# A change to a kernel

A Trainium2 kernel in raw Bass. Each change is traced through the code before it is run; then its result is given, and at the end why.

## The inputs

From the reference program:

~~~python
D_MODEL = 1024
BATCH = 1
SEQ = 256
DEPTH = 1
HEAD_DIM = 64
SB_HEADS = 8
MB_HEADS = 8
SB_WIDTH = SB_HEADS * HEAD_DIM
MB_WIDTH = MB_HEADS * HEAD_DIM
SB_QBLOCK = 128
MB_BLOCK = 256
MB_TOPK = 3
MB_QCHUNK = 64
REL_BUCKETS = 32
REL_MAX_DIST = 128
IN_WIDTH = 3 * SB_WIDTH + 3 * MB_WIDTH + 2 * D_MODEL
N_EXPERTS = 64
N_GROUPS = 8
TOPK_GROUPS = 4
TOPK_EXPERTS = 8
EXPERT_FF = 256
SHARED_FF = 256
ROUTED_SCALE = 2.5
MOE_ROW_BLOCK = 256
N_MOD = 6
EPS = 1e-6
NEG = -1e30
GRID_W = 64
NEG_INF = -1e30
NA_HEADS = 8
NA_HEAD_DIM = 64
NA_WIN_H = 8
NA_WIN_W = 16
NA_QBLOCK_W = 16
NA_BAND_W = NA_QBLOCK_W + NA_WIN_W
NA_WIDTH = NA_HEADS * NA_HEAD_DIM
MLA_HEADS = 8
MLA_QK_NOPE = 64
MLA_QK_ROPE = 32
MLA_V_DIM = 64
MLA_Q_LORA = 256
MLA_KV_LORA = 128
MLA_QBLOCK = 128
MLA_WIDTH = MLA_HEADS * MLA_V_DIM
ROPE_THETA = 10000.0
MIX_WIDTH = NA_WIDTH + MLA_WIDTH
D_IN = 3 * NA_WIDTH + MLA_Q_LORA + MLA_KV_LORA + MLA_QK_ROPE
D_FF = 2816
_drawn_inputs = setup_inputs
def setup_inputs(seed=0):
    out = dict(first_inputs(seed))
    for name, value in second_inputs(seed + 1).items():
        if name != "x":
            out[name + "_2"] = value
    return out
def setup_inputs(seed=0):
    import zlib
    import numpy as np
    out = dict(_drawn_inputs(seed))
    spreads = {}
    factors = {'mla_q_norm_g_2': 2.843, 'ffn2_post_g_2': 3.271}
    for name, (base, spread) in spreads.items():
        noise = np.random.default_rng([zlib.crc32(name.encode()), seed]).standard_normal(out[name].shape)
        drawn = base * np.exp(spread * noise) if base else spread * noise
        out[name] = __import__('jax').numpy.asarray(drawn.astype(out[name].dtype))
    for name, factor in factors.items():
        out[name] = (out[name] * factor).astype(out[name].dtype)
    return out
~~~

## The kernel

This version passes the check below. Parts that the changes do not touch are left out, as marked.

~~~python
import math
from contextlib import ExitStack
import concourse.bass as bass
import numpy as np
from concourse import mybir
ALU = mybir.AluOpType
ACT = mybir.ActivationFunctionType
F32 = mybir.dt.float32
F32R = mybir.dt.float32r
BF16 = mybir.dt.bfloat16
AX = mybir.AxisListType.X
P = 128
T = 256
TB = T // P
D = 1024
DC = D // P
HD = 64
NH = 8
E = 64
NGRP = 8
FF = 256
D_FF = 2816
EPS = 1e-6
BIG = 1e30
QW = 768
KVW = 1024
SMALL = 416
UNIT = 2048
N_WIN, N_FF = 10, D_FF // FF
ADA_COLS, ADA_ROUNDS = 4 * 512, 3
G_WIN = 0
G_WB = G_WIN + N_WIN
G_WO = G_WB + 2
# ... lines 34 to 41 stand in the diff
N_PAIR = (E + SPARE) // 2
C_ID, C_TRI, C_MASK, C_MIN, C_NA, C_COS, C_SIN, C_IOTA, C_END = 0, 128, 256, 384, 512, 576, 608, 640, 768
BX = 384
# ... lines 45 to 47 left out
def build(nc, a, out):
    ctx = ExitStack()
    with ctx:
# ... lines 51 to 54 left out
        raw_g = sb("raw_g", [P, 2, 2 * UNIT])
        raw_d = sb("raw_d", [P, 2, UNIT])
        g_hi = sb("g_hi", [P, 2, UNIT], F32R)
        g_lo = sb("g_lo", [P, 2, UNIT], F32R)
        d_hi = sb("d_hi", [P, UNIT], F32R)
        d_lo = sb("d_lo", [P, UNIT], F32R)
        ring_end = nc.sbuf_base
        xt_hi = sb("xt_hi", [P, DC, T], F32R)
        xt_lo = sb("xt_lo", [P, DC, T], F32R)
# ... lines 64 to 69 left out
        att = sb("att", [P, 3072])
# ... lines 71 to 79 left out
        def lay(base, end, dt, *wanted):
            made = []
            for name, shape in wanted:
                made.append(nc.alloc_sbuf_tensor_at(name, shape, dt, offset=base))
                base += (4 * int(np.prod(shape[1:])) + 31) // 32 * 32
            assert base <= end
            return made
# ... lines 87 to 107 left out
        def area(kib, n):
            return arena[:, int(kib * K):int(kib * K) + n]
# ... lines 110 to 134 left out
        outg = area(12, D)
# ... lines 136 to 139 left out
        v2 = area(8, TB * 512).rearrange("p (b n) -> p b n", b=TB)
        small = area(18, TB * SMALL).rearrange("p (b n) -> p b n", b=TB)
        qT2 = area(28, 4 * T).rearrange("p (m t) -> p m t", m=4)
        kT2 = area(32, 4 * T).rearrange("p (m t) -> p m t", m=4)
# ... lines 144 to 163 stand in the diff
        def slot(j, k):
            return 4 * (j - FIRST) + k if j >= FIRST else -1
# ... lines 166 to 176 left out
        def of_pair(t, hp):
            first = pair_heads(hp)[0]
# ... lines 179 to 186 left out
        def bank(i):
            return ps[i // 2][:, i % 2, :]
        ident = con[:, C_ID:C_ID + P]
# ... lines 190 to 205 left out
        M, OV = Stream("m_"), Stream("o_")
# ... lines 207 to 217 left out
        ev_a, ev_v = sem("ev_a"), sem("ev_v")
# ... lines 219 to 222 left out
        s_ps, s_max, s_exp, s_pt, s_ptc, s_o, s_fin = (sem("s_ps"), sem("s_max"), sem("s_exp"),
                                                       sem("s_pt"), sem("s_ptc"), sem("s_o"), sem("s_fin"))
        ot_ps, ot_hi, ot_lo = sem("ot_ps"), sem("ot_hi"), sem("ot_lo")
# ... lines 226 to 237 left out
        cn_ready, cn_ps, cn_hi, cn_lo = sem("cn_ready"), sem("cn_ps"), sem("cn_hi"), sem("cn_lo")
        na_ready, roped, mt_ps, mt_ev_a, mt_ev_v = (sem("na_ready"), sem("roped"), sem("mt_ps"),
                                                    sem("mt_ev_a"), sem("mt_ev_v"))
        s_out = sem("s_out")
        mla_ps = sem("mla_ps")
# ... lines 243 to 245 left out
        def raw_gated(g, u):
            return raw_g[:, g % 2, :].rearrange("p (g c n) -> p c g n", g=2, c=DC)[:, 4 * u:4 * u + 4, :, :]
        def dense_w(buf, u, c4, lo, n):
# ... lines 249 to 257 stand in the diff
        tok = [t[:, :, :].rearrange("p c t -> p (c t)").rearrange("p (b c n) -> p b c n", b=TB, c=DC)
               for t in (xt_hi, xt_lo)]
# ... lines 260 to 273 left out
        def turns(eng, n, first=0, by=2, rest=3, ahead=0):
# ... lines 275 to 284 left out
        def _(sp):
# ... lines 286 to 290 left out
            def load_dense(g, src, width=512, chunks=DC):
                half = chunks // 2
                for u in range(2):
                    free_g(g, u=u if dense_before(g) else 1)
                    dst = raw_dense(g, u)[:, 0:half * width].rearrange("p (c n) -> p c n", c=half)
                    sp.dma_start(dst, src[:, u * half:(u + 1) * half, :]).then_inc(M.landed_g[g % 2][u], 16)
# ... lines 297 to 440 left out
            def na_tables():
                sp.wait_ge(in_["nw"], 16)
                sp.wait_ge(summed, N_PAIR)
                for b in range(TB):
                    for rl in range(2):
                        for r in range(4):
                            off = (3 + r - 2 * b - rl) * P + 63
                            sp.dma_start(na_bias[b][rl * 64:(rl + 1) * 64, :, r * 64:(r + 1) * 64],
                                         bass.AP(n_dram.tensor, off, [[NH * NR - 1, 64], [NR, NH], [1, 64]]))\
# ... lines 450 to 469 stand in the diff
            gated_stream(M, G_FF2, D_FF2, N_FF, *ff_stream(a["ffn2_w_gu_2"][0], a["ffn2_w_down_2"][0]))
# ... lines 471 to 525 left out
        def _(act):
# ... lines 527 to 539 left out
            def split_hi(g, u, gated_tile=False, it=None, cols=UNIT, S=M, by=2):
                for half in ((0, 1) if gated_tile and u == 0 else () if gated_tile else (u,)):
                    act.wait_ge(S.landed_g[g % 2][half], at(16 * (g // 2 + 1), it, 8 * by))
                if g:
                    act.wait_ge(S.used_g, at(2 * g + u - 1, it, 2 * by))
                if gated_tile:
                    dst = g_hi[:, u, :].rearrange("p (c g n) -> p c g n", c=4, g=2)
                    act.activation(dst, raw_gated(g, u), ACT.Copy).then_inc(S.hi_g, 1)
                else:
                    act.activation(g_hi[:, u, 0:cols], raw_dense(g, u)[:, 0:cols], ACT.Copy).then_inc(S.hi_g, 1)
# ... lines 550 to 553 left out
            def squares(k, srcs, after, count, scratch):
                for i, src in enumerate(srcs):
                    act.wait_ge(after, count if isinstance(count, int) else count[i])
                    ins = act.activation(scratch(i), src, ACT.Square, accum_out=st[:, 16 + i:17 + i])
                ins.then_inc(ss_a, 1)
# ... lines 559 to 602 left out
            def sparse_phase():
# ... lines 604 to 611 left out
                def rows_down(s, it=None):
                    for m in range(2):
                        act.wait_ge(y_ps, at(4 * s + 2 * m + 2, it, 16))
                        act.activation(y_hi[:, m * 512:(m + 1) * 512], bank(5 + m), ACT.Copy).then_inc(y_a, 1)
                def pick_t(s, it=None):
                    act.wait_ge(w_row, at(s + 1, it, 4))
                    act.activation(pickT[:, s % 2, :], bank(6)[:, 0:T], ACT.Copy).then_inc(pt_sb, 1)
# ... lines 619 to 637 left out
                    body(s, it)
# ... lines 639 to 645 stand in the diff
                    ins = act.activation(s_buf[n % 2][:, j, :], s_buf[n % 2][:, j, :], ACT.Exp,
                                         bias=st[:, 32 + col:33 + col], accum_out=st[:, 40 + col:41 + col])
# ... lines 648 to 662 stand in the diff
            act.wait_ge(ada_bc, 4)
            act.activation(shift1, ps[0][:, :, :].rearrange("p a n -> p (a n)"), ACT.Copy).then_inc(ada_ev, 1)
# ... lines 665 to 668 left out
            def win_out(j):
                act.wait_ge(M.used_g, 2 * (G_WIN + j) + 2)
                src = bank(WIN_BANKS[j][0])
                if j in (0, 1, 3, 4):
                    dst = (qT, kT)[j % 3][j // 3][:, 0:2, :].rearrange("p m t -> p (m t)")
                    act.activation(dst, src, ACT.Copy, scale=0.125 if j % 3 == 0 else 1.0).then_inc(ev_a, 1)
                elif j in (2, 5):
                    act.wait_ge(h_ready, 2)
                    act.activation(v_tok[:, 0, (j // 3) * 512:(j // 3 + 1) * 512], src, ACT.Copy).then_inc(ev_a, 1)
                else:
                    act.wait_ge(in_["n1"], 16)
                    act.activation(sig[:, 0, (j - 6) * 512:(j - 5) * 512], src, ACT.Copy).then_inc(ev_a, 1)
            def sb_copy_scores(g):
                for i in range(2):
                    act.wait_ge(sb_z, 2 * g + i + 1)
                    act.activation(of_group(z_sb, g)[:, i * 384:(i + 1) * 384], bank(2 * (g % 2) + i)[:, 0:384],
                                   ACT.Copy).then_inc(sb_zc, 1)
# ... lines 686 to 772 left out
            act.activation(w_rt_hl[0], w_rt, ACT.Copy).then_inc(rt_whi, 1)
# ... lines 774 to 780 left out
            act.wait_ge(M.used_g, 2 * G_SH + 2)
# ... lines 782 to 792 left out
            squares(3, [x[:, b, :] for b in range(TB)], x_ready, (5, 6), lambda i: h[:, i, :])
            split_hi(G_FF1, 1, True)
            transposed(3)
# ... lines 796 to 810 stand in the diff
                else:
                    act.activation(small[:, 0, :], src[:, 0:SMALL], ACT.Copy).then_inc(ev_a, 1)
            def mla_done(u, b):
                if b:
                    act.wait_ge(M.used_g, 2 * G_MLA + u + 1)
                else:
                    act.wait_ge(mla_ps, u + 1)
# ... lines 818 to 880 stand in the diff
                    2 * (G_WO2 + 1) + 2, lambda i: h[:, i, :])
            split_hi(G_FF2, 0, True)
            squares(10, [x[:, b, :] for b in range(TB)], x_ready, (9, 10), lambda i: h[:, i, :])
# ... lines 884 to 889 left out
        def _(dve):
# ... lines 891 to 895 left out
            def split_lo(g, u, gated_tile=False, it=None, cols=UNIT, S=M, by=2):
                dve.wait_ge(S.hi_g, at(2 * g + u + 1, it, 2 * by))
                if gated_tile:
                    hi, lo = (t[:, u, :].rearrange("p (c g n) -> p c g n", c=4, g=2) for t in (g_hi, g_lo))
                    raw = raw_gated(g, u)
                else:
                    hi, lo, raw = g_hi[:, u, 0:cols], g_lo[:, u, 0:cols], raw_dense(g, u)[:, 0:cols]
                dve.tensor_tensor(lo, raw, hi.bitcast(F32), ALU.subtract).then_inc(S.lo_g, 1)
# ... lines 904 to 910 left out
            def scaled(dst, src, i, gain):
                return dve.scalar_tensor_tensor(out=dst, in0=src, scalar=st[:, 28 + i:29 + i], in1=gain,
                                                op0=ALU.mult, op1=ALU.mult)
# ... lines 914 to 968 left out
            def sparse_phase():
# ... lines 970 to 1004 left out
                def rows_down(s, it=None):
                    for m in range(2):
                        dve.wait_ge(y_a, at(2 * s + m + 1, it, 8))
                        hi, lo = (t[:, m * 512:(m + 1) * 512] for t in (y_hi, y_lo))
                        dve.tensor_tensor(lo, bank(5 + m), hi.bitcast(F32), ALU.subtract).then_inc(y_v, 1)
# ... lines 1010 to 1029 left out
                    body(s, it)
                rows_down(N_PAIR - 1)
# ... lines 1032 to 1042 stand in the diff
                    link(dve.tensor_tensor(s, z, na_bias[i % 2][:, first:second + 1:2, :], ALU.add))
                else:
                    link(dve.tensor_scalar(s, z, 96.0 ** -0.5, None, ALU.mult))
                dve.reduce_max(st[:, 32 + 2 * (n % 4):34 + 2 * (n % 4)], s, AX, negate=True).then_inc(s_max, 1)
            def sm_finish(n):
                i = n % 8
# ... lines 1049 to 1064 stand in the diff
            dve.tensor_copy(t_bias, bank(0)[0:NH, 0:BX]).then_inc(tb_sb, 1)
            def ada_sum(r):
# ... lines 1067 to 1071 left out
                if r == 2:
                    dve.wait_ge(in_["g2r"], 32)
                    link(ins)
                    half = mod_rows[0:2 * 32, :]
# ... lines 1076 to 1297 left out
            for b in range(TB):
                scaled(x[:, b, :], x[:, b, :], b, final_g).then_inc(x_ready, 1)
            def normed(k, gain):
                roots(k)
                for b in range(TB):
                    scaled(h[:, b, :], x[:, b, :], b, gain).then_inc(h_ready, 1)
# ... lines 1304 to 1310 left out
            split_lo(G_FF1, 0, True)
            normed(3, pre1)
# ... lines 1313 to 1326 stand in the diff
                else:
# ... lines 1328 to 1336 stand in the diff
                return (con[:, c + 16 * b:c + 16 * b + 16] for c in (C_COS, C_SIN))
# ... lines 1338 to 1344 stand in the diff
                q1, q2 = q3[:, :, 64:80], q3[:, :, 80:96]
                dve.tensor_tensor(tmp[0], q1, wide(cos), ALU.mult)
# ... lines 1347 to 1350 left out
                dve.tensor_tensor(q2, tmp[2], tmp[3], ALU.add).then_inc(roped, 1)
            def rope_key(b):
# ... lines 1353 to 1360 stand in the diff
                link(dve.tensor_tensor(t16[3], k1, sin, ALU.mult))
                dve.tensor_tensor(k3[:, :, 64:80], wide(t16[0]), wide(t16[1]), ALU.subtract)
                dve.tensor_tensor(k3[:, :, 80:96], wide(t16[2]), wide(t16[3]), ALU.add).then_inc(roped, 1)
# ... lines 1364 to 1435 stand in the diff
            split_lo(G_WO2 + 1, 1)
            add_normed(9, 2, mixpost, 1.0)
# ... lines 1438 to 1444 left out
        def _(pe):
            PASSES = ((0, 0), (0, 1), (1, 0))
# ... lines 1447 to 1454 left out
            def fresh(k, b, u):
                if k is not None:
                    pe.wait_ge(M.xt_lo, 4 * k + 2 * b + u + 1)
            def rows(out_, b, cs, w, n, start, stop, src=(xt_hi, xt_lo)):
                last = None
                for i, c in enumerate(cs):
                    for k, (s, m) in enumerate(PASSES):
                        last = pe.matmul(out_, src[s][:, c, b * P:(b + 1) * P], w((g_hi, g_lo)[m], i),
                                         start=start and i == 0 and k == 0,
                                         stop=stop and i == len(cs) - 1 and k == 2, skip_group_check=True)
                return last
            def ada_chunks(first, count):
                for i in range(first, first + count):
# ... lines 1468 to 1474 left out
                    for j in range(4):
                        pe.matmul(bank(1 if i < DC else 4)[32 * j:32 * j + 32, :], c_bc[:, i % DC, :],
                                  ada_chunk(i)[:, j * 512:(j + 1) * 512], start=i % DC == 0, stop=i % DC == DC - 1,
                                  skip_group_check=True).then_inc(ada_used, 1)
# ... lines 1479 to 1487 left out
            def dense(g, banks, n=512, k=None, between=None, after=None):
                for u in range(2):
                    pe.wait_ge(M.lo_g, 2 * g + u + 1)
                    for b in range(TB):
                        fresh(k, b, u)
                        last = rows(bank(banks[b])[:, 0:n], b, range(4 * u, 4 * u + 4),
                                    lambda t, i: t[:, u, i * n:(i + 1) * n], n, u == 0, u == 1)
                        if b == 0 and between:
                            between(u)
# ... lines 1497 to 1516 stand in the diff
                pe.wait_ge(S.lo_g, at(2 * g + u + 1, it, 4))
# ... lines 1518 to 1523 left out
                last.then_inc(S.used_g, 1)
# ... lines 1525 to 1563 left out
            def sparse_phase():
# ... lines 1565 to 1664 left out
                    body(s, it)
# ... lines 1666 to 1676 stand in the diff
                        lhsT, rhs = qTm[0:96, hd, b * P:(b + 1) * P], kTm[0:96, hd, :]
                    last = pe.matmul(bank(n % 2)[:, j * T:(j + 1) * T], lhsT, rhs, start=True, stop=True)
# ... lines 1679 to 1688 stand in the diff
                        last = pe.transpose(bank(2)[:, o:o + P], s_buf[n % 2][:, j, c * P:(c + 1) * P], ident)
# ... lines 1690 to 1702 stand in the diff
            def latents_t():
                pe.wait_ge(cn_ready, 1)
                for q in range(2):
                    for c in range(2 * q, min(2 * q + 2, 3)):
                        for b in range(TB):
                            o = ((c % 2) * TB + b) * P
# ... lines 1709 to 1719 stand in the diff
                for j in range(2):
# ... lines 1721 to 1727 stand in the diff
                for q in range(2):
# ... lines 1729 to 1736 stand in the diff
                if p % 4 == 0:
                    pe.wait_ge(M.lo_g, 2 * (G_WO2 + k) + u + 1)
                    pe.wait_ge(ot_lo, 2 + 2 * k + u + 1)
                last = rows(bank(4 + 2 * b + n), b, (4 * k + 2 * u, 4 * k + 2 * u + 1),
                            lambda w, i: w[:, u, i * D + n * 512:i * D + (n + 1) * 512], 512,
# ... lines 1742 to 1772 stand in the diff
            pe.matmul(bank(0)[0:NH, 0:BX], relb_in, bucket_in, start=True, stop=True).then_inc(tb_ps, 1)
# ... lines 1774 to 1779 left out
            pe.wait_ge(M.xt_lo, 4)
# ... lines 1781 to 1872 left out
                def between(u):
                    attend(slot(j, 2 * u))
                    if j and u == 0:
                        pe.wait_ge(ev_a, EV_A[G_WIN + j - 1])
                def after(u):
                    ada_at(j, u)
                    attend(slot(j, 2 * u + 1))
# ... lines 1880 to 1932 left out
            def over():
                pe.wait_ge(h_again, 1)
                transposes(0, OV, 4)
                pe.wait_ge(OV.xt_lo, 4)
# ... lines 1937 to 1941 left out
            pe.wait_ge(M.xt_lo, 16)
            zero_sums()
# ... lines 1944 to 1978 stand in the diff
            transposes(5)
            pe.wait_ge(M.xt_lo, 24)
            zero_sums()
            gated_phase("ff2")
def distance_buckets():
# ... lines 1984 to 1988 left out
    rows = np.zeros((33, BX), np.float32)
    rows[bucket, np.arange(BX)] = dist >= 0
    rows[32] = np.where(dist >= 0, 0.0, -BIG)
# ... lines 1992 to 2001 left out
    first = np.clip(c - 8, 0, 48)[:, None]
# ... lines 2003 to 2031 left out
~~~

## The check

Each version is built for the chip and then run in the instruction-level simulator with its race detector on. The run must end, and the outputs must be finite and agree with the reference within bounds. A version can fail by a data race, a semaphore race, a deadlock, NaN or inf, wrong values, a read of memory that it has not written, or a refusal by the build. The simulator fills memory that was never written with NaN and refuses most reads of bytes that still belong to an earlier tile.

## Change 1, to the kernel above

~~~diff
--- before.py
+++ after.py
@@ -34,8 +34,8 @@
 G_SH = G_WO + 2
 G_FF1 = G_SH + 1
 G_WIN2 = G_FF1 + N_FF
-G_MLA = G_WIN2 + 4
-G_WO2 = G_MLA + 1
+G_MLA = G_WIN2 + 2
+G_WO2 = G_WIN2 + 5
 G_FF2 = G_WO2 + 2
 D_SH, D_FF1, D_FF2 = 0, 1, 1 + N_FF
 ROWS, SPARE = 64, 4
@@ -144,20 +144,19 @@
         q_tok = area(36, TB * QW).rearrange("p (b n) -> p b n", b=TB)
         kv_tok = area(42, TB * KVW).rearrange("p (b n) -> p b n", b=TB)
         k_full = raw_d[:, 0, 0:TB * QW].rearrange("p (b n) -> p b n", b=TB)
-        qTm = area(0, NH * T).rearrange("p (h t) -> p h t", h=NH)
-        kTm = att[:, 1024:3072].rearrange("p (h t) -> p h t", h=NH)
+        qTm, kTm = lay(ring_end - 4 * 2 * UNIT, ring_end, F32, ("qTm", [P, NH, T]), ("kTm", [P, NH, T]))
         rope_t = raw_d[:, 1, 0:4 * TB * NH * 16].rearrange("p (i b n) -> p i b n", i=4, b=TB)
         norm_tmp = raw_d[:, 1, 1024:2048]
+        rope_k = raw_d[:, 0, TB * QW:TB * QW + 4 * TB * 16].rearrange("p (i b n) -> p i b n", i=4, b=TB)
         cn_hl = [t[:, 0:3 * T].rearrange("p (c t) -> p c t", c=3) for t in (d_hi, d_lo)]
-        W_K, W_Q, W_SMALL, W_V = range(G_WIN2, G_WIN2 + 4)
-        WIN2_COLS = ((512, 512), (0, 512), (1536, SMALL), (1024, 512))
-        NA_FIRST, MLA_FIRST, END_SLOT = 5, 16, 26
+        W_SMALL, W_Q, W_K, W_V = G_WIN2, G_WIN2 + 1, G_MLA + 1, G_MLA + 2
+        WIN2_COLS = {W_SMALL: (1536, SMALL), W_Q: (0, 512), W_K: (512, 512), W_V: (1024, 512)}
+        WIN2_BANK = {W_SMALL: 4, W_Q: 6, W_K: 4, W_V: 6}
+        UKV_BANKS, UQ_BANKS = ((4, 5), (0, 1)), ((2, 3), (6, 7))
         def kv_parts(b, i):
-            src = bank(4 + 2 * b + i).rearrange("p (h n) -> p h n", h=4)
+            src = bank(UKV_BANKS[b][i]).rearrange("p (h n) -> p h n", h=4)
             return ((k_full[:, b, i * 384:(i + 1) * 384].rearrange("p (h n) -> p h n", h=4)[:, :, 0:64], src[:, :, 0:64]),
                     (kv_tok[:, b, i * 512:(i + 1) * 512].rearrange("p (h n) -> p h n", h=4)[:, :, 64:128], src[:, :, 64:128]))
-        def slot2(j, k):
-            return 4 * (j - 2) + k
         SB_OUT = (0, 2, 0, 2)
         FIRST = 3
         WIN_BANKS = [(5 + 2 * j % 3, 5 + (2 * j + 1) % 3) for j in range(N_WIN)]
@@ -249,9 +248,9 @@
             return buf[:, u, c4 * 512 + lo:c4 * 512 + lo + n]
         EV_A, EV_V = {}, {}
         n_a = n_v = 0
-        for g in [*range(G_WIN, G_WIN + N_WIN), *range(G_WIN2, G_WIN2 + 4)]:
-            n_a += 1
-            n_v += 1
+        for g in [*range(G_WIN, G_WIN + N_WIN), W_SMALL, W_Q, G_MLA, W_K, W_V]:
+            n_a += 8 if g == G_MLA else 1
+            n_v += 4 if g == G_MLA else 1
             EV_A[g], EV_V[g] = n_a, n_v
         PHASES = {"sh": (M, G_SH, D_SH, 0, 1), "over": (OV, 0, 0, 0, E), "ff1": (M, G_FF1, D_FF1, 1, N_FF),
                   "ff2": (M, G_FF2, D_FF2, 1 + N_FF, N_FF)}
@@ -450,20 +449,25 @@
                                 .then_inc(in_["nb"], 16)
             gated_stream(M, G_FF1, D_FF1, N_FF, *ff_stream(a["ffn1_w_gu_2"][0], a["ffn1_w_down_2"][0]), na_tables)
             w_in2 = a["w_in_2"][0].rearrange("(p c) n -> p c n", c=DC)
-            for t, (lo, w) in enumerate(WIN2_COLS):
-                load_dense(G_WIN2 + t, w_in2[:, :, lo:lo + w], w)
+            def load_win2(g):
+                lo, w = WIN2_COLS[g]
+                load_dense(g, w_in2[:, :, lo:lo + w], w)
+            load_win2(W_SMALL)
+            load_win2(W_Q)
             for i, n in enumerate(("na_out_norm_g_2", "mla_out_norm_g_2")):
                 sp.dma_start(outg[:, i * 512:(i + 1) * 512], a[n].to_broadcast([P, 512])).then_inc(in_["outg"], 16)
             sp.dma_start(qn_g, a["mla_q_norm_g_2"].to_broadcast([P, 256])).then_inc(in_["outg"], 16)
             sp.dma_start(kvn_g, a["mla_kv_norm_g_2"].to_broadcast([P, 128])).then_inc(in_["outg"], 16)
             g = G_MLA
             free_g(g)
-            sp.dma_start(raw_g[:, g % 2, 0:2 * QW].rearrange("p (c n) -> p c n", c=2),
-                         a["mla_w_uq_2"][0].rearrange("(c p) n -> p c n", p=P)).then_inc(M.landed_g[g % 2][0], 16)
-            sp.dma_start(raw_g[:, g % 2, UNIT:UNIT + KVW], a["mla_w_ukv_2"][0]).then_inc(M.landed_g[g % 2][1], 16)
+            sp.dma_start(raw_g[:, g % 2, 0:KVW], a["mla_w_ukv_2"][0]).then_inc(M.landed_g[g % 2][0], 16)
+            sp.dma_start(raw_g[:, g % 2, UNIT:UNIT + 2 * QW].rearrange("p (c n) -> p c n", c=2),
+                         a["mla_w_uq_2"][0].rearrange("(c p) n -> p c n", p=P)).then_inc(M.landed_g[g % 2][1], 16)
+            load_win2(W_K)
+            load_win2(W_V)
             w_out2 = a["w_out_2"][0].rearrange("(c p) n -> p c n", p=P)
             for i in range(2):
-                load_dense(G_WO2 + i, w_out2[:, 4 * i:4 * i + 4, :], D, 4)
+                load_dense(G_WO2 + i, w_out2[:, 4 * (1 - i):4 * (1 - i) + 4, :], D, 4)
             sp.wait_ge(s_fin, 24)
             sp.dma_start(pre2, a["ffn2_pre_g_2"].to_broadcast([P, D])).then_inc(in_["ff2g"], 16)
             sp.dma_start(post2, a["ffn2_post_g_2"].to_broadcast([P, D])).then_inc(in_["ff2g"], 16)
@@ -639,7 +643,7 @@
                 rows_down(N_PAIR - 1)
             def sm_exp(n):
                 act.wait_ge(s_max, n + 1)
-                if n % 8 >= 4:
+                if n >= 12:
                     act.wait_ge(s_fin, n - 3)
                 for j in range(2):
                     col = 2 * (n % 4) + j
@@ -648,15 +652,14 @@
                 ins.then_inc(s_exp, 1)
             def sm_copy_weights(n):
                 act.wait_ge(s_pt, n + 1)
-                if n % 8 >= 2:
+                if n >= 10:
                     act.wait_ge(s_o, n - 1)
                 act.activation(pT_sb(1, n), bank(2), ACT.Copy).then_inc(s_ptc, 1)
             def attend2(s):
-                for k, first in ((1, NA_FIRST), (2, MLA_FIRST)):
-                    if 0 <= s - first - 2 < 8:
-                        sm_copy_weights(8 * k + s - first - 2)
-                    if 0 <= s - first - 1 < 8:
-                        sm_exp(8 * k + s - first - 1)
+                if 0 <= s - 2 < 16:
+                    sm_copy_weights(8 + s - 2)
+                if 0 <= s - 1 < 16:
+                    sm_exp(8 + s - 1)
             act.wait_ge(in_["c"], 16)
             act.activation(c_sil, c_col, ACT.Silu).then_inc(c_silu, 1)
             squares(0, [x[:, b, :] for b in range(TB)], in_["x"], 16, lambda i: h[:, i, :])
@@ -796,15 +799,15 @@
             gated_phase("ff1", 2)
             squares(4, [ps[b][:, :, :].rearrange("p a n -> p (a n)") for b in range(TB)], M.used_d, D_FF1 + N_FF + 1,
                     lambda i: h[:, i, :])
-            split_hi(G_WIN2, 0)
+            split_hi(W_SMALL, 0, cols=4 * SMALL)
             squares(5, [x[:, b, :] for b in range(TB)], x_ready, (7, 8), lambda i: h[:, i, :])
-            split_hi(G_WIN2, 1)
+            split_hi(W_SMALL, 1, cols=4 * SMALL)
             transposed(4)
             def win2_out(g):
                 act.wait_ge(M.used_g, 2 * g + 2)
-                src = bank(4 + 2 * ((g - G_WIN2) % 2))
+                src = bank(WIN2_BANK[g])
                 if g in (W_K, W_Q):
-                    dst = (kT2, qT2)[g - W_K][:, 0:2, :].rearrange("p m t -> p (m t)")
+                    dst = (kT2 if g == W_K else qT2)[:, 0:2, :].rearrange("p m t -> p (m t)")
                     act.activation(dst, src, ACT.Copy, scale=0.125 if g == W_Q else 1.0).then_inc(ev_a, 1)
                 elif g == W_V:
                     act.activation(v2[:, 0, :], src, ACT.Copy).then_inc(ev_a, 1)
@@ -818,63 +821,58 @@
             def mla_weights_t(q):
                 act.wait_ge(mt_ps, q + 1)
                 dst = (qTm, kTm)[q // 4][0:96, (q % 4) * 2:(q % 4) * 2 + 2, :].rearrange("p h t -> p (h t)")
-                act.activation(dst, bank(4 + q % 4)[0:96, :], ACT.Copy).then_inc(mt_ev_a, 1)
+                act.activation(dst, bank(q % 4)[0:96, :], ACT.Copy).then_inc(mt_ev_a, 1)
             def mixed_t(k):
                 for q in range(2):
                     act.wait_ge(ot_ps, 2 + 2 * k + q + 1)
                     act.activation(xt_hi[:, 4 * k + 2 * q:4 * k + 2 * q + 2, :].rearrange("p c t -> p (c t)"),
-                                   bank((2, 0)[k] + q), ACT.Copy).then_inc(ot_hi, 1)
+                                   bank((4, 0)[k] + q), ACT.Copy).then_inc(ot_hi, 1)
             split_hi(W_Q, 0)
-            win2_out(W_K)
+            win2_out(W_SMALL)
             split_hi(W_Q, 1)
-            split_hi(W_SMALL, 0, cols=4 * SMALL)
-            win2_out(W_Q)
-            split_hi(W_SMALL, 1, cols=4 * SMALL)
-            split_hi(W_V, 0)
-            win2_out(W_SMALL)
-            split_hi(W_V, 1)
             act.wait_ge(ev_a, EV_A[W_SMALL])
             srcs = [small[:, b, lo:hi] for b in range(TB) for lo, hi in ((0, 256), (256, 384))]
             squares(6, srcs, ev_v, EV_V[W_SMALL], lambda i: norm_tmp[:, i * 256:i * 256 + srcs[i].shape[-1]])
-            split_hi(G_MLA, 0, cols=2 * QW)
-            attend2(6)
+            split_hi(G_MLA, 0, cols=KVW)
             for q in range(2):
                 act.wait_ge(cn_ps, q + 1)
                 w = 2 if q == 0 else 1
                 act.activation(cn_hl[0][:, 2 * q:2 * q + w, :].rearrange("p c t -> p (c t)"), bank(4 + q)[:, 0:w * T],
                                ACT.Copy).then_inc(cn_hi, 1)
-            attend2(7)
-            win2_out(W_V)
-            attend2(8)
-            split_hi(G_MLA, 1, cols=KVW)
+            split_hi(G_MLA, 1, cols=2 * QW)
+            win2_out(W_Q)
             for b in range(TB):
                 mla_done(0, b)
-                for i in range(2):
-                    act.activation(q_tok[:, b, i * 384:(i + 1) * 384], bank(4 + 2 * b + i)[:, 0:384], ACT.Copy)\
-                        .then_inc(ev_a, 1)
-                attend2(9 + b)
-            split_hi(G_WO2, 0)
+                if b:
+                    split_hi(W_K, 0)
+                for dst, src in kv_parts(b, 0):
+                    act.activation(dst, src, ACT.Copy).then_inc(ev_a, 1)
             for b in range(TB):
                 mla_done(1, b)
-                for dst, src in kv_parts(b, 0):
-                    act.activation(dst, src, ACT.Copy).then_inc(ev_a, 1)
-                attend2(11 + b)
-            split_hi(G_WO2, 1)
-            attend2(13)
-            mla_weights_t(0)
-            attend2(14)
-            mla_weights_t(2)
-            attend2(15)
-            mla_weights_t(4)
-            mla_weights_t(6)
-            squares(7, [h[:, b, 0:512] for b in range(TB)], s_fin, (15, 16), lambda i: norm_tmp[:, i * 512:(i + 1) * 512])
-            attend2(17)
-            mixed_t(0)
-            for s in range(18, END_SLOT + 1):
+                for i in range(2):
+                    act.activation(q_tok[:, b, i * 384:(i + 1) * 384], bank(UQ_BANKS[b][i])[:, 0:384], ACT.Copy)\
+                        .then_inc(ev_a, 1)
+            split_hi(W_K, 1)
+            for q in range(0, 8, 2):
+                mla_weights_t(q)
+            split_hi(W_V, 0)
+            for s in range(1, 19):
                 attend2(s)
-                if s == 23:
+                if s == 3:
+                    win2_out(W_K)
+                    split_hi(W_V, 1)
+                if s == 7:
+                    split_hi(G_WO2, 0)
+                if s == 11:
+                    squares(7, [h[:, b, 512:1024] for b in range(TB)], s_fin, (15, 16),
+                            lambda i: norm_tmp[:, i * 512:(i + 1) * 512])
+                    win2_out(W_V)
+                    split_hi(G_WO2, 1)
+                if s == 12:
+                    mixed_t(0)
+                if s == 17:
                     split_hi(G_WO2 + 1, 0)
-            squares(8, [h[:, b, 512:1024] for b in range(TB)], s_fin, (23, 24), lambda i: att[:, i * 512:(i + 1) * 512])
+            squares(8, [h[:, b, 0:512] for b in range(TB)], s_fin, (23, 24), lambda i: att[:, i * 512:(i + 1) * 512])
             split_hi(G_WO2 + 1, 1)
             mixed_t(1)
             squares(9, [ps[2 + b][:, :, :].rearrange("p a n -> p (a n)") for b in range(TB)], M.used_g,
@@ -1032,11 +1030,11 @@
             def sm_logits(n):
                 i = n % 8
                 dve.wait_ge(s_ps, n + 1)
-                if i >= 2:
+                if n >= 10:
                     dve.wait_ge(s_pt, n - 1)
                 s = s_buf[n % 2]
                 z = bank(n % 2).rearrange("p (h k) -> p h k", h=2)
-                if n < 16:
+                if n >= 16:
                     if i == 0:
                         dve.wait_ge(na_ready, 2)
                     first, second = pair_heads(i // 2)
@@ -1049,16 +1047,15 @@
                 dve.wait_ge(s_o, n + 1)
                 inv = st[:, 48 + 2 * (n % 4):50 + 2 * (n % 4)]
                 link(dve.reciprocal(inv, st[:, 40 + 2 * (n % 4):42 + 2 * (n % 4)]))
-                lo = 512 * (n // 8 - 1)
+                lo = 512 if n < 16 else 0
                 dve.tensor_tensor(of_pair(h[:, i % 2, lo:lo + 512], i // 2),
                                   bank(3)[:, 0:2 * HD].rearrange("p (h d) -> p h d", h=2),
                                   inv.unsqueeze(2).to_broadcast([P, 2, HD]), ALU.mult).then_inc(s_fin, 1)
             def attend2(s):
-                for k, first in ((1, NA_FIRST), (2, MLA_FIRST)):
-                    if 0 <= s - first < 8:
-                        sm_logits(8 * k + s - first)
-                    if 0 <= s - first - 3 < 8:
-                        sm_finish(8 * k + s - first - 3)
+                if 0 <= s < 16:
+                    sm_logits(8 + s)
+                if 0 <= s - 3 < 16:
+                    sm_finish(8 + s - 3)
             dve.wait_ge(c_silu, 1)
             dve.tensor_copy(c_bc[:, :, :], c_sil.unsqueeze(2).to_broadcast([P, DC, 32])).then_inc(c_wide, 1)
             dve.wait_ge(tb_ps, 1)
@@ -1313,14 +1310,14 @@
             transposed(3)
             gated_phase("ff1", early=1)
             add_normed(4, 0, post1, 0.5)
-            split_lo(W_K, 0)
+            split_lo(W_SMALL, 0, cols=4 * SMALL)
             normed(5, mixpre)
             transposed(4)
             def win2_out(g):
                 dve.wait_ge(M.used_g, 2 * g + 2)
-                src = bank(5 + 2 * ((g - G_WIN2) % 2))
+                src = bank(WIN2_BANK[g] + 1)
                 if g in (W_K, W_Q):
-                    dst = (kT2, qT2)[g - W_K][:, 2:4, :].rearrange("p m t -> p (m t)")
+                    dst = (kT2 if g == W_K else qT2)[:, 2:4, :].rearrange("p m t -> p (m t)")
                     dve.tensor_scalar(dst, src, 0.125 if g == W_Q else 1.0, None, ALU.mult).then_inc(ev_v, 1)
                 elif g == W_V:
                     dve.tensor_copy(v2[:, 1, :], src).then_inc(ev_v, 1)
@@ -1328,9 +1325,9 @@
                     dve.tensor_copy(small[:, 1, :], src[:, 0:SMALL]).then_inc(ev_v, 1)
             def key_part(b):
                 if b:
-                    dve.wait_ge(M.used_g, 2 * G_MLA + 2)
+                    dve.wait_ge(M.used_g, 2 * G_MLA + 1)
                 else:
-                    dve.wait_ge(mla_ps, 2)
+                    dve.wait_ge(mla_ps, 1)
                 for dst, src in kv_parts(b, 1):
                     dve.tensor_copy(dst, src).then_inc(ev_v, 1)
             def angles(b):
@@ -1338,7 +1335,7 @@
             def wide(t):
                 return t.unsqueeze(1).to_broadcast([P, NH, 16])
             def rope_query(b):
-                dve.wait_ge(ev_a, EV_A[W_V] + 2 * b + 2)
+                dve.wait_ge(ev_a, EV_A[W_Q] + 4 + 2 * b + 2)
                 q3 = q_tok[:, b, :].rearrange("p (h n) -> p h n", h=NH)
                 cos, sin = angles(b)
                 tmp = [rope_t[:, i, b, :].rearrange("p (h n) -> p h n", h=NH) for i in range(4)]
@@ -1353,8 +1350,7 @@
                 k3 = k_full[:, b, :].rearrange("p (h n) -> p h n", h=NH)
                 cos, sin = angles(b)
                 k1, k2 = small[:, b, 384:400], small[:, b, 400:416]
-                t16 = [rope_t[:, i, b, 0:16] for i in range(4)]
-                dve.wait_ge(roped, b + 1)
+                t16 = [rope_k[:, i, b, :] for i in range(4)]
                 dve.tensor_tensor(t16[0], k1, cos, ALU.mult)
                 dve.tensor_tensor(t16[1], k2, sin, ALU.mult)
                 dve.tensor_tensor(t16[2], k2, cos, ALU.mult)
@@ -1364,72 +1360,61 @@
             def mla_weights_t(q):
                 dve.wait_ge(mt_ps, q + 1)
                 dst = (qTm, kTm)[q // 4][0:96, (q % 4) * 2:(q % 4) * 2 + 2, :].rearrange("p h t -> p (h t)")
-                dve.tensor_copy(dst, bank(4 + q % 4)[0:96, :]).then_inc(mt_ev_v, 1)
+                dve.tensor_copy(dst, bank(q % 4)[0:96, :]).then_inc(mt_ev_v, 1)
             def mixed_scaled(k):
                 roots(7 + k)
                 for b in range(TB):
-                    hv = h[:, b, k * 512:(k + 1) * 512]
-                    scaled(hv, hv, b, outg[:, k * 512:(k + 1) * 512]).then_inc(cn_ready, 1)
+                    lo = 512 * (1 - k)
+                    hv = h[:, b, lo:lo + 512]
+                    scaled(hv, hv, b, outg[:, lo:lo + 512]).then_inc(cn_ready, 1)
             def mixed_t(k):
                 for q in range(2):
                     dve.wait_ge(ot_hi, 2 + 2 * k + q + 1)
                     hi, lo = (t[:, 4 * k + 2 * q:4 * k + 2 * q + 2, :].rearrange("p c t -> p (c t)") for t in (xt_hi, xt_lo))
-                    dve.tensor_tensor(lo, bank((2, 0)[k] + q), hi.bitcast(F32), ALU.subtract).then_inc(ot_lo, 1)
-            split_lo(W_K, 1)
+                    dve.tensor_tensor(lo, bank((4, 0)[k] + q), hi.bitcast(F32), ALU.subtract).then_inc(ot_lo, 1)
+            split_lo(W_SMALL, 1, cols=4 * SMALL)
             split_lo(W_Q, 0)
-            win2_out(W_K)
+            win2_out(W_SMALL)
             split_lo(W_Q, 1)
-            split_lo(W_SMALL, 0, cols=4 * SMALL)
-            win2_out(W_Q)
-            split_lo(W_SMALL, 1, cols=4 * SMALL)
-            split_lo(W_V, 0)
-            win2_out(W_SMALL)
-            split_lo(W_V, 1)
             dve.wait_ge(in_["outg"], 64)
             roots(6)
             for b in range(TB):
                 scaled(small[:, b, 0:256], small[:, b, 0:256], 2 * b, qn_g)
                 ins = scaled(small[:, b, 256:384], small[:, b, 256:384], 2 * b + 1, kvn_g)
             ins.then_inc(cn_ready, 1)
-            attend2(5)
-            split_lo(G_MLA, 0, cols=2 * QW)
-            attend2(6)
+            for b in range(TB):
+                rope_key(b)
+            split_lo(G_MLA, 0, cols=KVW)
             for q in range(2):
                 dve.wait_ge(cn_hi, q + 1)
                 w = 2 if q == 0 else 1
                 hi, lo = (t[:, 2 * q:2 * q + w, :].rearrange("p c t -> p (c t)") for t in cn_hl)
                 dve.tensor_tensor(lo, bank(4 + q)[:, 0:w * T], hi.bitcast(F32), ALU.subtract).then_inc(cn_lo, 1)
-            attend2(7)
-            win2_out(W_V)
-            attend2(8)
-            split_lo(G_MLA, 1, cols=KVW)
-            attend2(9)
+            split_lo(G_MLA, 1, cols=2 * QW)
+            win2_out(W_Q)
+            key_part(0)
+            key_part(1)
+            split_lo(W_K, 0)
             rope_query(0)
-            attend2(10)
-            key_part(0)
-            split_lo(G_WO2, 0)
-            attend2(11)
-            key_part(1)
             rope_query(1)
-            attend2(12)
-            for b in range(TB):
-                rope_key(b)
-            attend2(13)
-            mla_weights_t(1)
-            attend2(14)
-            mla_weights_t(3)
-            attend2(15)
-            mla_weights_t(5)
-            mla_weights_t(7)
-            attend2(16)
-            mixed_scaled(0)
-            attend2(17)
-            mixed_t(0)
-            attend2(18)
-            split_lo(G_WO2, 1)
-            for s in range(19, END_SLOT + 1):
+            split_lo(W_K, 1)
+            for q in range(1, 8, 2):
+                mla_weights_t(q)
+            split_lo(W_V, 0)
+            for s in range(19):
                 attend2(s)
-                if s == 23:
+                if s == 3:
+                    win2_out(W_K)
+                    split_lo(W_V, 1)
+                if s == 7:
+                    split_lo(G_WO2, 0)
+                if s == 11:
+                    win2_out(W_V)
+                    mixed_scaled(0)
+                if s == 12:
+                    mixed_t(0)
+                    split_lo(G_WO2, 1)
+                if s == 17:
                     split_lo(G_WO2 + 1, 0)
             mixed_scaled(1)
             mixed_t(1)
@@ -1497,20 +1482,24 @@
                     last.then_inc(M.used_g, 1)
                     if after:
                         after(u)
-            def features(g, banks, between=None, after=None):
-                for u in range(2):
+            def feature_rows(g, banks, u, m):
+                for c in range(4):
+                    for k, (s, w) in enumerate(PASSES):
+                        last = pe.matmul(bank(banks[m // 2])[:, (m % 2) * T:(m % 2 + 1) * T],
+                                         (g_hi, g_lo)[w][:, u, c * 512 + m * P:c * 512 + (m + 1) * P],
+                                         (xt_hi, xt_lo)[s][:, 4 * u + c, :],
+                                         start=u == 0 and c == 0 and k == 0 and m % 2 == 0,
+                                         stop=u == 1 and c == 3 and k == 2, skip_group_check=True)
+                return last
+            def features(g, banks, between=None, after=None, us=range(2)):
+                for u in us:
                     pe.wait_ge(M.lo_g, 2 * g + u + 1)
                     for m in range(4):
-                        for c in range(4):
-                            for k, (s, w) in enumerate(PASSES):
-                                last = pe.matmul(bank(banks[m // 2])[:, (m % 2) * T:(m % 2 + 1) * T],
-                                                 (g_hi, g_lo)[w][:, u, c * 512 + m * P:c * 512 + (m + 1) * P],
-                                                 (xt_hi, xt_lo)[s][:, 4 * u + c, :],
-                                                 start=u == 0 and c == 0 and k == 0 and m % 2 == 0,
-                                                 stop=u == 1 and c == 3 and k == 2, skip_group_check=True)
+                        last = feature_rows(g, banks, u, m)
+                        if m == 3:
+                            last.then_inc(M.used_g, 1)
                         if m == 1 and between:
                             between(u)
-                    last.then_inc(M.used_g, 1)
                     if after:
                         after(u)
             def gate_up(S, g, q, u, it=None, k=None):
@@ -1666,11 +1655,11 @@
                 scatter(N_PAIR - 1)
             def sm_score(n):
                 i = n % 8
-                if i >= 2:
+                if n >= 10:
                     pe.wait_ge(s_max, n - 1)
                 for j in range(2):
                     hd, b = pair_heads(i // 2)[j], i % 2
-                    if n < 16:
+                    if n >= 16:
                         r, m = slice((hd % 2) * 64, (hd % 2) * 64 + 64), hd // 2
                         lhsT, rhs = qT2[r, m, b * P:(b + 1) * P], kT2[r, m, :]
                     else:
@@ -1679,10 +1668,8 @@
                 last.then_inc(s_ps, 1)
             def sm_turn(n):
                 pe.wait_ge(s_exp, n + 1)
-                if n % 8:
+                if n > 8:
                     pe.wait_ge(s_ptc, n)
-                elif n == 16:
-                    pe.wait_ge(ot_lo, 4)
                 for j in range(2):
                     for c in range(TB):
                         o = (j * TB + c) * P
@@ -1690,13 +1677,13 @@
                 last.then_inc(s_pt, 1)
             def sm_output(n):
                 pe.wait_ge(s_ptc, n + 1)
-                if n % 8:
+                if n > 8:
                     pe.wait_ge(s_fin, n)
                 for j in range(2):
                     for c in range(TB):
                         o = (j * TB + c) * P
                         hd = pair_heads(n % 8 // 2)[j]
-                        v = v2[:, c, hd * HD:(hd + 1) * HD] if n < 16 else kv_tok[:, c, hd * 128 + 64:hd * 128 + 128]
+                        v = v2[:, c, hd * HD:(hd + 1) * HD] if n >= 16 else kv_tok[:, c, hd * 128 + 64:hd * 128 + 128]
                         last = pe.matmul(bank(3)[:, j * HD:(j + 1) * HD], pT_sb(1, n)[:, o:o + P], v,
                                          start=c == 0, stop=c == TB - 1)
                 last.then_inc(s_o, 1)
@@ -1709,11 +1696,10 @@
                             last = pe.transpose(bank(4 + q)[:, o:o + P], small[:, b, c * P:(c + 1) * P], ident)
                     last.then_inc(cn_ps, 1)
             def mla_heads_t(q):
-                if q % 4 == 0:
-                    pe.wait_ge(roped, 2 * (q // 4) + 2)
                 if q == 0:
-                    pe.wait_ge(ev_v, EV_V[W_V] + 4)
-                    pe.wait_ge(ev_a, EV_A[W_V] + 8)
+                    pe.wait_ge(roped, 4)
+                    pe.wait_ge(ev_v, EV_V[G_MLA])
+                    pe.wait_ge(ev_a, EV_A[G_MLA])
                 if q >= 4:
                     pe.wait_ge((mt_ev_a, mt_ev_v)[q % 2], (q - 4) // 2 + 1)
                 src = (q_tok, k_full)[q // 4]
@@ -1721,7 +1707,7 @@
                     hd = (q % 4) * 2 + j
                     for b in range(TB):
                         o = (j * TB + b) * P
-                        last = pe.transpose(bank(4 + q % 4)[0:96, o:o + P], src[:, b, hd * 96:(hd + 1) * 96], ident)
+                        last = pe.transpose(bank(q % 4)[0:96, o:o + P], src[:, b, hd * 96:(hd + 1) * 96], ident)
                 last.then_inc(mt_ps, 1)
             def mixed_t(k):
                 pe.wait_ge(cn_ready, 1 + 2 * k + 2)
@@ -1729,8 +1715,8 @@
                     for m in (2 * q, 2 * q + 1):
                         for b in range(TB):
                             o = ((m % 2) * TB + b) * P
-                            last = pe.transpose(bank((2, 0)[k] + q)[:, o:o + P],
-                                                h[:, b, k * 512 + m * P:k * 512 + (m + 1) * P], ident)
+                            lo = 512 * (1 - k) + m * P
+                            last = pe.transpose(bank((4, 0)[k] + q)[:, o:o + P], h[:, b, lo:lo + P], ident)
                     last.then_inc(ot_ps, 1)
             def mixed_out(k, p):
                 u, b, n = p // 4, p // 2 % 2, p % 2
@@ -1742,31 +1728,46 @@
                             k == 0 and u == 0, k == 1 and u == 1)
                 if p % 4 == 3:
                     last.then_inc(M.used_g, 1)
+            def key_piece(m):
+                if m == 0:
+                    pe.wait_ge(M.lo_g, 2 * W_K + 2)
+                last = feature_rows(W_K, (4, 5), 1, m)
+                if m == 3:
+                    last.then_inc(M.used_g, 1)
+            def value_piece(p):
+                u, b, half = p // 4, p // 2 % 2, p % 2
+                if p % 4 == 0:
+                    pe.wait_ge(M.lo_g, 2 * W_V + u + 1)
+                c0 = 2 * half
+                last = rows(bank(6 + b), b, range(4 * u + c0, 4 * u + c0 + 2),
+                            lambda t, i: t[:, u, (c0 + i) * 512:(c0 + i + 1) * 512], 512, p % 4 % 2 == 0 and u == 0,
+                            half == 1 and u == 1)
+                if p % 4 == 3:
+                    last.then_inc(M.used_g, 1)
             def attend2(s):
-                if s == NA_FIRST:
-                    pe.wait_ge(ev_a, EV_A[W_Q])
-                    pe.wait_ge(ev_v, EV_V[W_Q])
-                if s == NA_FIRST + 1:
-                    latents_t()
-                if s == NA_FIRST + 3:
+                if s == 0:
+                    pe.wait_ge(mt_ev_a, 4)
+                    pe.wait_ge(mt_ev_v, 4)
+                for m in {0: (0,), 1: (1,), 2: (2, 3)}.get(s, ()):
+                    key_piece(m)
+                if 3 <= s < 11:
+                    value_piece(s - 3)
+                if 13 <= s < 19:
+                    mixed_out(0, s - 13)
+                if s == 8:
+                    pe.wait_ge(ev_a, EV_A[W_K])
+                    pe.wait_ge(ev_v, EV_V[W_K])
+                if 0 <= s - 2 < 16:
+                    sm_turn(8 + s - 2)
+                if s == 11:
                     pe.wait_ge(ev_a, EV_A[W_V])
                     pe.wait_ge(ev_v, EV_V[W_V])
-                if s == MLA_FIRST:
-                    pe.wait_ge(mt_ev_a, 4)
-                    pe.wait_ge(mt_ev_v, 4)
-                if s == MLA_FIRST + 1:
+                if 0 <= s - 3 < 16:
+                    sm_output(8 + s - 3)
+                if 0 <= s < 16:
+                    sm_score(8 + s)
+                if s == 12:
                     mixed_t(0)
-                for k, first in ((1, NA_FIRST), (2, MLA_FIRST)):
-                    if 0 <= s - first - 2 < 8:
-                        sm_turn(8 * k + s - first - 2)
-                    if 0 <= s - first - 3 < 8:
-                        sm_output(8 * k + s - first - 3)
-                    if 0 <= s - first < 8:
-                        sm_score(8 * k + s - first)
-                for q in {13: (0, 1), 14: (2, 3), 15: (4, 5, 6, 7)}.get(s, ()):
-                    mla_heads_t(q)
-                if s >= MLA_FIRST + 3:
-                    mixed_out(0, s - MLA_FIRST - 3)
             pe.wait_ge(in_["relb"], 16)
             pe.wait_ge(in_["bucket"], 16)
             pe.wait_ge(set_up, 3)
@@ -1944,35 +1945,35 @@
             gated_phase("ff1")
             transposes(4)
             pe.wait_ge(M.xt_lo, 20)
-            for j in range(4):
-                b0 = 4 + 2 * (j % 2)
-                def between(u):
-                    attend2(slot2(j, 2 * u))
-                def after(u):
-                    attend2(slot2(j, 2 * u + 1))
-                if j >= 2:
-                    pe.wait_ge(ev_a, EV_A[G_WIN2 + j - 2])
-                    pe.wait_ge(ev_v, EV_V[G_WIN2 + j - 2])
-                if j < 2:
-                    features(G_WIN2 + j, (b0, b0 + 1))
-                else:
-                    dense(G_WIN2 + j, (b0, b0 + 1), WIN2_COLS[j][1], between=between, after=after)
+            dense(W_SMALL, (4, 5), SMALL)
+            def in_queries(u):
+                if u:
+                    latents_t()
+            features(W_Q, (6, 7), between=in_queries)
             pe.wait_ge(cn_lo, 2)
-            for u, (cs, step, n) in enumerate((((0, 1), QW, 384), ((2,), KVW, 512))):
+            for u, (cs, step, n, banks) in enumerate((((2,), KVW, 512, UKV_BANKS), ((0, 1), QW, 384, UQ_BANKS))):
                 pe.wait_ge(M.lo_g, 2 * G_MLA + u + 1)
                 for b in range(TB):
-                    if u:
-                        pe.wait_ge(ev_a, EV_A[W_V] + 2 * b + 2)
-                    elif b:
-                        pe.wait_ge(ev_a, EV_A[W_V])
-                        pe.wait_ge(ev_v, EV_V[W_V])
+                    if u and b:
+                        pe.wait_ge(ev_a, EV_A[W_Q])
+                        pe.wait_ge(ev_v, EV_V[W_Q])
                     for i in range(2):
-                        last = rows(bank(4 + 2 * b + i)[:, 0:n], b, cs,
+                        last = rows(bank(banks[b][i])[:, 0:n], b, cs,
                                     lambda w, c: w[:, u, c * step + i * n:c * step + (i + 1) * n], n, True, True, cn_hl)
                     last.then_inc(M.used_g if b else mla_ps, 1)
-                    attend2(8 + 2 * u + b)
-            for s in range(12, END_SLOT + 1):
+            def in_keys(u):
+                for q in range(4):
+                    mla_heads_t(q)
+            def after_keys(u):
+                for q in range(4, 8):
+                    mla_heads_t(q)
+            pe.wait_ge(ev_a, EV_A[W_Q] + 2)
+            pe.wait_ge(ev_v, EV_V[W_Q] + 2)
+            features(W_K, (4, 5), between=in_keys, after=after_keys, us=(0,))
+            for s in range(19):
                 attend2(s)
+            for p in (6, 7):
+                mixed_out(0, p)
             mixed_t(1)
             for p in range(8):
                 mixed_out(1, p)
~~~

### Trace

1. The diff in order, without judgement.
 - Constants: G_MLA = G_WIN2+2, W_SMALL = +0, W_Q = +1, W_K = +3, W_V = +4, G_WO2 = +5.
 - Buffers: qTm and kTm move to the last 16 KiB below `ring_end`. New are `rope_k` in raw_d[:,0] and the tables WIN2_BANK, UKV_BANKS and UQ_BANKS.
 - EV_A and EV_V: G_MLA now counts 8 on ACT and 4 on DVE.
 - SP: W_SMALL, W_Q, outg and norm gains, MLA (ukv in half 0, uq in half 1), W_K, W_V, then w_out2 halves swapped.
 - ACT and DVE: new order. MLA attention is n = 8..15 and NA is n = 16..23, in one run of slots s = 0..18.
 - PE: `feature_rows`, `key_piece` and `value_piece` are new, with a new `attend2`, and transposes now go to banks 0-3.

2. Does the new home of qTm and kTm fit, and is it free? Each takes 4*8*256 = 8192 bytes, together 16384 = 4*2*UNIT, so `assert base <= end` holds with equality. The bytes are those of d_hi and d_lo, which also hold `cn_hl`. The writers wait on `mt_ps`, which PE raises after all MLA matmuls that read `cn_hl`, and the Trainium skill says matmuls complete in program order. Free.

3. Does `rope_k` overlap k_full? k_full ends at element 1536, and rope_k is 1536..1663 of 2048. `rope_t` is 1024 elements of raw_d[:,1], below norm_tmp. Disjoint, so the removed `roped` wait protected only the old shared scratch.

4. Ring trips. `split_hi(g,u)` waits used_g >= 2g+u-1.
 - MLA u=0 needs 2*G_MLA-1, given by W_Q u=0.
 - W_K u=0 needs 2*G_MLA+1, which `mla_done(0,1)` has just seen.
 - W_V u=0 needs 2*W_K+1, from `features(..., us=(0,))`.
 - W_V u=1 needs 2*W_K+2, from `key_piece(3)` at s=2.
 - WO2 u=0 needs 2*W_V+1, from `value_piece(3)` at s=6.
 All are reachable.

5. Banks before the loop.
 - Latents go to 4 and 5 after `cn_ready` 1, which follows the evacuation of W_SMALL.
 - ukv b=0 takes 4,5 after `cn_lo` 2, and b=1 takes 0,1.
 - uq b=0 takes 2,3. b=1 takes 6,7 after the ev waits for W_Q.
 - W_K takes 4,5 after EV[W_Q]+2 on both counters, that is bank 4 by ACT and bank 5 by DVE.
 - `mla_heads_t(0)` waits for both full MLA counts and roped 4 (two keys, two queries). q=4..7 wait for the evacuation of the same bank.
 No bank is taken early.

6. Counts. ACT makes 2*2 kv copies and 2*2 q copies, total 8. DVE makes 2*2, total 4. `rope_query(b)` waits EV_A[W_Q]+4+2b+2, which is the b-th pair of q copies. These agree with the tables.

7. `value_piece`: p=0 gives u=0, b=0, half=0, start True, chunks 0,1. p=1 gives chunks 2,3 with start False. p=7 gives u=1, b=1, half=1, stop True, chunks 6,7 with weight columns (2+i)*512. The sum matches the dense one.

8. The slots, first trip. PE s=0 issues score(8), and DVE s=0 runs logits(8) waiting s_ps >= 9. At s=3 PE issues value_piece(0), turn(9), output(8), score(11). DVE runs logits(11) and finish(8), then win2_out(W_K), whose used_g count was reached at PE s=2. Progress is made.

9. At s=8 PE waits for ev_a and ev_v of W_K before score(16). Both engines did `win2_out(W_K)` after their s=3, and DVE's logits(11) needed only score(11). That wait is several slots behind and closes.

10. The second such wait is at s=11. Could the engines wait on each other there? PE's text order is:
 - `sm_turn(8 + s - 2)` = turn(17)
 - `if s == 11: pe.wait_ge(ev_a, EV_A[W_V])`, `pe.wait_ge(ev_v, EV_V[W_V])`
 - `sm_output(8 + s - 3)` = output(16)
 - `sm_score(8 + s)` = score(19)
 So score(19) comes after the wait on ev_v.

11. DVE at s=11: the loop calls `attend2(s)` first, and `if s == 11: win2_out(W_V)` follows. `attend2(11)` begins with `sm_logits(19)`, whose first line is `dve.wait_ge(s_ps, n + 1)`, so s_ps >= 20. PE raises s_ps once per score, and after score(18) at s=10 it stands at 19. The twentieth increment belongs to score(19).

12. Could ev_v reach EV_V[W_V] another way? The table puts W_V last, one above EV_V[W_K]. The only DVE increment left is `dve.tensor_copy(v2[:, 1, :], src).then_inc(ev_v, 1)`, inside win2_out(W_V). ev_v stays at EV_V[W_V]-1. Even if logits(19) passed, `sm_finish(16)` in the same `attend2(11)` would wait for s_o 17, from output(16), also behind PE's wait.

13. Does ACT break the cycle? ACT at s=11 runs copy(17), needing s_pt 18 from turn(17), ahead of PE's wait, and s_o 16 from output(15). exp(18) needs s_max 19, done at DVE s=10. squares(7) needs s_fin 16, from finish(15) at DVE s=10. ACT then does its own win2_out(W_V) and gives ev_a, but never ev_v. The cycle is between PE and DVE alone, on every schedule.

14. Remaining places. The outg, qn_g and kvn_g loads now follow only the W_Q load, so they may start earlier against whatever the arena held before. The lines placing post1 and mixpre are left out, so no finding rests there. The swapped w_out2 halves agree with `4 * (1 - i)`, `lo = 512 * (1 - k)` and h[512:1024] for MLA. `mixed_out(0, p)` runs p=0..5 in s=13..18, then 6,7, all eight pieces. mixed_t(0) in banks 4,5 follows the W_K evacuation.

15. Weighing: the layout, ring and counts hold. The certain fault is at s=11: PE waits for DVE's copy of v2, while DVE waits for score(19) or output(16), both behind that wait. A race from the earlier gain loads is only possible. The forecast is a deadlock.

Verdict before the run: it deadlocks (chance of passing: 4 in 100).

### Result

The version deadlocked.

~~~text
DeadlockException: Deadlock detected!
simulate(): machine quiescent with 13 timeline(s) still parked — deadlock:
  Core 0: DVE waits for PE, PE waits for DVE.
  The program has branches, so an instruction said to be still to come may never run.
  Core 0: DVE is stuck at I-3014 (EventSemaphore, just before kernel.py:1041): s_ps (Sem200) is 19 and must be >= 20. PE I-7017 (Matmult, kernel.py:1667) would add 1, but comes 6 instructions after I-7010, where PE is stuck; 4 more instructions would add to it.
  Core 0: PE is stuck at I-7010 (EventSemaphore, just before kernel.py:1687): ev_v (Sem184) is 17 and must be >= 18. DVE I-3023 (TensorCopy, kernel.py:1323) would add 1, but comes 5 instructions after I-3014, where DVE is stuck.
  Core 0: SP is stuck
~~~

## Trying a fix

Steps 10 to 12 found it: DVE holds at s_ps 19 of 20 for score(19), PE at ev_v 17 of 18 for win2_out(W_V). DVE must copy v2 before attend2(11). Likewise mended: mixed_out(0, 1) overwrites bank 5 knowing only ot_lo 3; likely, gain loads overtake normed(5, mixpre).

~~~diff
--- before.py
+++ after.py
@@ -455,10 +455,10 @@
             load_win2(W_SMALL)
             load_win2(W_Q)
+            g = G_MLA
+            free_g(g)
             for i, n in enumerate(("na_out_norm_g_2", "mla_out_norm_g_2")):
                 sp.dma_start(outg[:, i * 512:(i + 1) * 512], a[n].to_broadcast([P, 512])).then_inc(in_["outg"], 16)
             sp.dma_start(qn_g, a["mla_q_norm_g_2"].to_broadcast([P, 256])).then_inc(in_["outg"], 16)
             sp.dma_start(kvn_g, a["mla_kv_norm_g_2"].to_broadcast([P, 128])).then_inc(in_["outg"], 16)
-            g = G_MLA
-            free_g(g)
             sp.dma_start(raw_g[:, g % 2, 0:KVW], a["mla_w_ukv_2"][0]).then_inc(M.landed_g[g % 2][0], 16)
             sp.dma_start(raw_g[:, g % 2, UNIT:UNIT + 2 * QW].rearrange("p (c n) -> p c n", c=2),
@@ -1409,6 +1409,7 @@
                 if s == 7:
                     split_lo(G_WO2, 0)
+                if s == 10:
+                    win2_out(W_V)
                 if s == 11:
-                    win2_out(W_V)
                     mixed_scaled(0)
                 if s == 12:
@@ -1723,5 +1724,5 @@
                 if p % 4 == 0:
                     pe.wait_ge(M.lo_g, 2 * (G_WO2 + k) + u + 1)
-                    pe.wait_ge(ot_lo, 2 + 2 * k + u + 1)
+                    pe.wait_ge(ot_lo, 5 + u if k else 4)
                 last = rows(bank(4 + 2 * b + n), b, (4 * k + 2 * u, 4 * k + 2 * u + 1),
                             lambda w, i: w[:, u, i * D + n * 512:i * D + (n + 1) * 512], 512,
~~~

PE issues value_piece(7) at s=10 before anything DVE needs for its own s=10, so the moved copy can run, and ACT's s=11 needs only turn(17), ahead of PE's wait. Waiting for ot_lo 4 frees banks 4 and 5 and is met at s=12. The gain loads wait only for the W_SMALL split. The remaining risk is an overlap in left-out buffer lines that the deadlock hid. Chance of passing: 77 in 100.

The patched version passed the check.

The pass confirms that the cycle is gone; it proves neither the `ot_lo` hunk nor the gain-load hunk alone, and the patched version was not run on a chip. The forecast's "needs only turn(17)" is false: ACT's s=11 also waits for s_max 19, s_o 16 and s_fin 16. The gain-load hunk guesses at left-out lines: it adds order not shown to be needed and gives up the loads' earlier start.

## Why change 1 failed

The deciding rule comes from the code: a wait on an in-order queue must be met by an increment that needs, directly or through other engines, nothing queued behind that wait. Before the change, DVE ran `win2_out(W_V)` between `attend2(7)` and `attend2(8)`, and PE waited for it in slot 8, so the copy stood ahead of DVE's body of that slot.

The bank hazard has its own rule: a matmul may overwrite what a bank held only after the last read of it. It was harmless before, when `mixed_t(0)` used banks 2 and 3 and `mixed_out` used banks 4 to 7. No run showed it.

A chip would hang on the cycle too: these are ordinary semaphore waits, and the Trainium skill's page on debugging hangs names an unsatisfiable set of waits as a cause.

The trace in hindsight. Steps 10 to 12 decided the case, and they hold.

Step 1 is too wide in "transposes now go to banks 0-3": that holds for `mla_heads_t`, while `mixed_t(0)` moves from banks 2 and 3 to banks 4 and 5, as step 14 says.

Step 9 is false in "needed only score(11)": logits(11) also waits for s_pt 10, raised by turn(9), which PE issues in slot 3, so its conclusion stands.

Step 14 passed over a second fault, which no run showed: `mixed_out(0, 1)` starts bank 5 after a wait for only ot_lo 3, while DVE's read of bank 5 gives ot_lo 4. PE's other waits by then reach only DVE's finish(17), ahead of its `mixed_t(0)`. The patched version waits for 4.

The gain-load doubt in steps 14 and 15 rested on left-out lines. The patched version moves those loads behind `free_g(G_MLA)`, so its pass does not settle whether they needed it.

To carry over. When a software-pipelined loop places a cross-engine wait inside a slot and its producer after the same slot's body on the other engine, check that this body needs, directly or through a third engine, nothing the waiting engine issues after the wait. When a transpose's banks become a later matmul's output, check every bank's evacuation count, not only the first.
